# A change to a kernel

A Trainium2 kernel in raw Bass. Each change is traced through the code before it is run; then its result is given, and at the end why.

## The inputs

From the reference program:

~~~python
D_MODEL = 1024
BATCH = 1
SEQ = 512
DEPTH = 1
D_MIX = D_MODEL
HEAD_DIM = 64
RWKV_WIDTH = D_MIX // 2
SB_WIDTH = D_MIX - RWKV_WIDTH
RWKV_HEADS = RWKV_WIDTH // HEAD_DIM
SB_HEADS = SB_WIDTH // HEAD_DIM
DECAY_LORA = 64
ICLR_LORA = 64
SHIFT_COLS = 3 * RWKV_WIDTH + DECAY_LORA + ICLR_LORA
RWKV_COLS = SHIFT_COLS + RWKV_WIDTH
SB_COLS = 4 * SB_WIDTH
IN_COLS = RWKV_COLS + SB_COLS
Q_BLOCK = 128
NORM_EPS = 1e-6
GN_EPS = 64e-5
N_MIXERS = 4
CHUNK = 64
CONV_K = 5
PLE_DIM = 256
GDN_QK_HEADS = 8
GDN_V_HEADS = 16
GDN_HEAD_DIM = 128
GDN_KEY_WIDTH = GDN_QK_HEADS * GDN_HEAD_DIM
GDN_VAL_WIDTH = GDN_V_HEADS * GDN_HEAD_DIM
GDN_CONV_CH = 2 * GDN_KEY_WIDTH + GDN_VAL_WIDTH
GDN_IN = GDN_CONV_CH + GDN_VAL_WIDTH + 4 * GDN_V_HEADS
M2_D_INNER = 2 * D_MODEL
M2_HEAD_DIM = 64
M2_HEADS = M2_D_INNER // M2_HEAD_DIM
M2_GROUPS = 4
M2_HEADS_PER_GROUP = M2_HEADS // M2_GROUPS
M2_STATE = 128
M2_CONV_CH = M2_D_INNER + 2 * M2_GROUPS * M2_STATE
HG_EXPAND = 128
GLA_HEADS = 4
def setup_inputs(seed=0):
    out = dict(first_inputs(seed))
    for name, value in second_inputs(seed + 1).items():
        if name != "x":
            out[name + "_2"] = value
    return out
def setup_inputs(seed=0):
    import zlib
    import numpy as np
    out = dict(_drawn_inputs(seed))
    spreads = {}
    factors = {'decay_w2': 3.48,
     'k_k': 6.434,
     'k_a': 4.229,
     'rwkv_ln_w': 4.797,
     'rwkv_ln_b': 7.968,
     'sb_norm_g': 4.571,
     'gdn_norm_w_2': 5.218,
     'moe_b_group_2': 140.477,
     'moe_b_router_2': 18.805}
    for name, (base, spread) in spreads.items():
        noise = np.random.default_rng([zlib.crc32(name.encode()), seed]).standard_normal(out[name].shape)
        drawn = base * np.exp(spread * noise) if base else spread * noise
        out[name] = jnp.asarray(drawn.astype(out[name].dtype))
    for name, factor in factors.items():
        out[name] = (out[name] * factor).astype(out[name].dtype)
    return out
~~~

## The kernel

This version passes the check below. Parts that the changes do not touch are left out, as marked.

~~~python
from contextlib import ExitStack
import math
import numpy as np
import concourse.bass as bass
from concourse import mybir
F32 = mybir.dt.float32
BF16 = mybir.dt.bfloat16
U8 = mybir.dt.uint8
U32 = mybir.dt.uint32
I32 = mybir.dt.int32
ALU = mybir.AluOpType
ACT = mybir.ActivationFunctionType
X_AXIS = mybir.AxisListType.X
P = 128
SEQ, D = 512, 1024
NT = SEQ // P
ND = D // P
HD = 64
# ... lines 19 to 34 left out
class Steps:
# ... lines 36 to 40 left out
    def step(self, name=None):
        self.k += 1
        if name is not None:
            self.names[name] = self.k
        n, self.owed = 1 + self.owed, 0
        return self.sem, self.unit * n
    def skip(self, name):
        self.k += 1
        self.names[name] = self.k
        self.owed += 1
# ... lines 51 to 57 left out
    def at(self, name, i=None):
        if "steps" in self.names or "per iteration" in self.names:
            return self.sem, self.value(self.names[name], i)
        return self.sem, self.value(self.names.get(name, 1), i)
# ... lines 62 to 79 left out
def build(nc, a, out, book):
    ctx = ExitStack()
    def sb(name, shape, dt=F32):
# ... lines 83 to 110 left out
    ps = ctx.enter_context(nc.psum_tensor("ps", [P, 8, 512], F32))
# ... lines 112 to 185 left out
        for name, at, n in PARAMS:
# ... lines 187 to 205 left out
        act.activation(rstd, rstd, ACT.Exp, scale=-0.5).then_inc(*su_act.step("rstd"))
# ... lines 207 to 213 left out
    def _(pool):
# ... lines 215 to 217 left out
        def keep(out_, in_, pattern, op, base, mult):
            link(pool.affine_select(out=out_, in_=in_, pattern=pattern, compare_op=op, fill=0.0, base=base,
                                    channel_multiplier=mult))
        link(pool.memset(ones[:], 1.0))
        keep(GE[:], ones[:], [[-1, P]], ALU.is_ge, 0, 1)
        keep(ident[:], GE[:], [[1, P]], ALU.is_ge, 0, -1)
# ... lines 224 to 226 left out
        pool.memset(mixraw[:, :, 0:1], 0.0).then_inc(*su_pool.step())
# ... lines 228 to 230 left out
        keep(LE[:], ones[:], [[1, P]], ALU.is_ge, 0, -1)
        keep(LT[:], ones[:], [[1, P]], ALU.is_gt, 0, -1)
        keep(GT[:], ones[:], [[-1, P]], ALU.is_gt, 0, 1)
        keep(pairs[:, 0:HD], ones[:, 0:HD], [[0, HD]], ALU.is_gt, HD, -1)
        keep(pairs[:, HD:P], ones[:, HD:P], [[0, HD]], ALU.is_ge, -HD, 1)
# ... lines 236 to 239 left out
        for lv in range(LEVELS - 1):
# ... lines 241 to 246 left out
            src = ones[:].rearrange("p (b h r) -> p b h r", h=2, r=half)[:, :, 0, :]
            pat = [[-2 * half, blocks], [0, half]]
            neg = [[2 * half, blocks], [0, half]]
            keep(low, src, pat, ALU.is_ge, -half, 1)
            keep(low, low, neg, ALU.is_gt, 2 * half, -1)
            keep(up, src, pat, ALU.is_ge, 0, 1)
            keep(up, up, neg, ALU.is_gt, half, -1)
# ... lines 254 to 339 left out
    mixraw = take(3, SEQ + 1)
    loraraw = take(SEQ + 1)
    gpair = take(SEQ)
# ... lines 343 to 379 left out
    TRI = sum(WID)
# ... lines 381 to 386 left out
    qk = xflat[:, 2 * TRI:2 * TRI + 2 * SEQ].rearrange("p (j t) -> p j t", j=2)
# ... lines 388 to 399 left out
    rw_pe, rw_dve, rw_act, rw_pool = steps("rwkv_products"), steps("rwkv_vector"), steps("rwkv_scalar"), steps("rwkv_pool")
# ... lines 401 to 419 left out
    BASE = 4
# ... lines 421 to 467 left out
    def _(sp):
# ... lines 469 to 480 left out
        def body(n, last):
            for s in (rw_in, rw2_in, sb_in):
                s.begin(n)
            sp.wait_ge(*rw_pe.at("decay a", n - 1))
# ... lines 485 to 487 left out
            sp.wait_ge(*rw_pe.at("projected", n - 1))
# ... lines 489 to 509 left out
    def _(pe):
# ... lines 511 to 516 left out
        for j in range(4):
            for k in range(ND):
                mm = pe.matmul(ps[:, FIRST[j], :], wq[:, k, j, :], hT[:, k, :], start=(k == 0), stop=(k == ND - 1))
            mm.then_inc(*lo_pe.step(f"proj {j}"))
# ... lines 521 to 523 left out
            mm = pe.matmul(ps[:, 1 + h, :], ones[:], gate[:, 512 * h:512 * h + 512], start=True, stop=True)
        mm.then_inc(*lo_pe.step("gate rows"))
        pe.wait_ge(sb0_in, 64)
        for j in range(2):
            for k in range(ND):
                mm = pe.matmul(ps[:, 5 + j, :], wsb[:, k, j, :], hT[:, k, :], start=(k == 0), stop=(k == ND - 1))
            mm.then_inc(*lo_pe.step(f"sb {j}"))
        lo_pe.close()
        NEXT = [(wsb, 0, "sb q"), (wsb, 1, "sb k"), (wq, 0, "proj 0"), (wq, 1, "proj 1"), (wq, 2, "proj 2"), (wq, 3, "projected")]
        KEPT = ["sb q", "sb k", "raw 0", "raw 1"]
        def next_products(n, lo, hi):
            for s in range(lo, hi):
                i, k = s // ND, s % ND
                w, j, name = NEXT[i]
                if k == 0 and i >= 2:
                    pe.wait_ge(*rw_act.at(KEPT[i - 2], n))
# ... lines 540 to 547 stand in the diff
            pe.wait_ge(*lo_act.end())
            pe.wait_ge(*lo_dve.end())
            pe.wait_ge(*lo_pool.end())
            pe.wait_ge(*rw_act.at("sb k", n - 1))
            for j in range(NT):
                for h in range(2):
                    r = slice(h * HD, h * HD + HD)
                    pe.matmul(ZP[h][:, OFF[j]:OFF[j] + WID[j]], qk[r, 1, j * P:(j + 1) * P], qk[r, 0, j * P:SEQ], start=(j < 3), stop=False)
            for h in range(2):
                for j in range(NT):
                    mm = pe.matmul(ZP[h][:, OFF[j]:OFF[j] + P], mask_by[:], mask_of[:], start=False, stop=(j != 1))
                mm.then_inc(*rw_pe.step(f"sb z {h}"))
            pe.wait_ge(*rw_dve.at("var eps", n - 1))
            pe.wait_ge(*rw_act.at("raw 3", n - 1))
            pe.wait_ge(*rw2_in.at("in", n))
            for j in range(2):
                r = slice(j * HD, j * HD + HD)
                mm = pe.matmul(ps[:, 7 - j, :], w2a2[r, :], lora[r, :], start=True, stop=True)
                mm.then_inc(*rw_pe.step("decay a"))
# ... lines 567 to 599 left out
            for c in range(NT):
# ... lines 601 to 605 left out
                for j, src in enumerate((BK[:, 0, cs], BK[:, 1, cs], rkv[:, 2, cs])):
                    mm = pe.transpose(ps[:, 7 - c % 2, j * P:(j + 1) * P], src, ident[:])
# ... lines 608 to 631 left out
            def among_levels(lo, hi):
                if not last:
                    next_products(n, lo, hi)
                    return
                if lo == 0:
                    pe.wait_ge(o1_in, 16 * ND)
                for e in range(12 * lo // AMONG, 12 * hi // AMONG):
                    mixed_part(pe, 5 + e // 6, e % 6, e % 6 + 1)
                for s in range(lo, hi):
                    if s % ND == ND - 1:
                        rw_pe.skip(NEXT[s // ND][2])
            def attended(js):
                for j in js:
                    for h in range(2):
                        r = slice(h * HD, h * HD + HD)
                        mm = pe.matmul(ps[r, 7, j * P:SEQ], vtok[:, j, r], wt[:, h, OFF[j]:OFF[j] + WID[j]], start=(j == 0),
                                       stop=(j == NT - 1))
                return mm
            def straight(h, k):
                return ps[:, 1 + 2 * h, k * HD:(k + 1) * HD]
            def crossed(h, k):
                return ps[:, 2 + 2 * h, k * HD:(k + 1) * HD]
            pe.wait_ge(*rw_act.at(f"tok {NT - 1}", n))
            attended((0, 1))
            attended((2, 3)).then_inc(*rw_pe.step("sb O"))
            if not last:
                pe.wait_ge(*sb_in.at("in", n))
# ... lines 659 to 665 stand in the diff
                    pe.wait_ge(*rw_dve.at("based" if lv == BASE else f"T {h} {lv - 1}", n))
                    pe.nop().then_inc(admitted, 1)
                    if not top and not joined:
                        for k in range(2):
                            for q, o in (HALF, HALF[::-1]):
                                pe.matmul(straight(h, k)[q, :], N_[q, h, k, q], TTc[q, h, k, :], start=True, stop=True)
                                mm = pe.matmul(crossed(h, k)[o, :], N_[q, h, k + 2, q], TTc[q, h, k + 2, :], start=True, stop=True)
                    else:
                        for c in range(NT):
                            if top:
                                mm = pe.matmul(straight(h, c)[HALF[0], :], N_[HALF[1], h, c, HALF[0]], TTc[HALF[1], h, c, :], start=True, stop=True)
                                continue
                            for to, of in (QUARTER[0:2], QUARTER[2:4]):
                                mm = pe.matmul(straight(h, c)[to, QB:HD], N_[of, h, c, to], TTc[of, h, c, QB:HD], start=True, stop=True)
                    mm.then_inc(*rw_pe.step(f"V {h} {lv}"))
# ... lines 681 to 693 stand in the diff
                        pe.wait_ge(*rw_dve.at(f"turned {h} {lv}", n))
                    pe.nop().then_inc(admitted, 1)
                    if not top and not joined:
                        for k in range(2):
                            for q, o in (HALF, HALF[::-1]):
                                pe.matmul(straight(h, k + 2)[q, :], Xc[q, 0, h, k, :], Vc[q, h, k, :], start=True, stop=True)
                                mm = pe.matmul(crossed(h, k + 2)[o, :], Xc[q, 1, h, k + 2, :], Vc[q, h, k + 2, :], start=True, stop=True)
                    else:
                        for c in range(NT):
                            if top:
                                mm = pe.matmul(crossed(h, c)[HALF[0], :], Tc[HALF[0], h, c, :], Vc[HALF[0], h, c, :], start=True, stop=True)
                                continue
                            for to in QUARTER[::2]:
# ... lines 707 to 716 stand in the diff
            pe.wait_ge(*rw_dve.at("sb sums eps", n))
            def fill(c, slot):
                at = 4 * c + slot
                if last:
                    for s in range(SLOT[at], SLOT[at + 1]):
                        if s % ND == ND - 1:
                            rw_pe.skip(NEXT[s // ND][2])
                    for e in range(12 * at // 16, 12 * (at + 1) // 16):
                        mixed_part(pe, 3 + e // 6, e % 6, e % 6 + 1)
                else:
                    next_products(n, SLOT[at], SLOT[at + 1])
            for c in range(NT):
                cs = slice(c * P, c * P + P)
                if c:
                    pe.wait_ge(*rw_act.at(f"RU {c - 1}", n))
                for h in range(2):
# ... lines 733 to 750 left out
                    pe.matmul(ps[:, 2, 0:P], tok[:, c, 1, :], tok[:, c, 2, :], start=True, stop=False)
                pe.wait_ge(*rw_act.at(f"U {c}", n))
                if c < NT - 1:
                    pe.matmul(ps[:, 2, 0:P], tok[:, c, 0, :], U, start=False, stop=True).then_inc(*rw_pe.step(f"S1 {c}"))
                fill(c, 2)
                for part in range(2):
                    for h in range(2):
                        r = slice(h * HD, h * HD + HD)
                        of = tok[:, c, 2, r] if part else U[:, r]
                        mm = pe.matmul(ps[r, 7, cs], of, Q[:, h, c, 2 * part + 1, :], start=(c == 0 and part == 0), stop=(part == 1),
                                       skip_group_check=True)
                mm.then_inc(*rw_pe.step(f"Y {c}"))
                fill(c, 3)
            if last:
                mixed_part(pe, 0, 0, 1)
# ... lines 766 to 772 stand in the diff
            pe.matmul(ps[:, 7, :], pairs[:], ysq, start=True, stop=True).then_inc(*rw_pe.step("var"))
            if last:
# ... lines 775 to 781 stand in the diff
    def _(act):
        def link(ins, name=None):
            ins.then_inc(*S.step(name))
            act.wait_ge(*S.last())
        after(act, SETUP[:2])
        S = lo_act
        act.wait_ge(*su_pool.at("edges"))
        act.wait_ge(*lo_pe.at("z"))
        link(act.activation(loraraw[:, 1:SEQ + 1], ps[:, 2, :], ACT.Copy), "z")
        act.wait_ge(*lo_dve.at("clamped"))
        link(act.activation(tmp2[0:HD, 0, :], tmp2[0:HD, 0, :], ACT.Exp, scale=-2.0))
        link(act.activation(tmp2[0:HD, 0, :], tmp2[0:HD, 0, :], ACT.Ln, bias=1.0))
        link(act.activation(tmp2[0:HD, 0, :], tmp2[0:HD, 0, :], ACT.Exp, scale=-1.0), "exp")
        for j in range(4):
            act.wait_ge(*lo_pe.at(f"proj {j}"))
            act.activation(mixraw[:, j, 1:SEQ + 1] if j < 3 else gpair, ps[:, FIRST[j], :], ACT.Copy).then_inc(*lo_act.step())
        QSCALE = (HD ** -0.5, 1.0)
        for j in range(2):
            act.wait_ge(*lo_pe.at(f"sb {j}"))
            act.activation(qk[:, j, :], ps[:, 5 + j, :], ACT.Copy, scale=QSCALE[j]).then_inc(*lo_act.step())
# ... lines 802 to 805 left out
        def body(n, last):
# ... lines 807 to 849 left out
                    of = QUARTER[(r + 2 * swap) % 4]
                    act.activation(into[QUARTER[r], swap], ps[of, 4:6, :].rearrange("p b (c t) -> p (b c) t", c=NT)[:, :, of].rearrange("p m (h c) -> p m h c", h=2),
                                   ACT.Copy).then_inc(*rw_act.step("packed"))
            for h in range(2):
                act.activation(N_[:, h, :, :].rearrange("p c t -> p (c t)"), ps[:, 4 + h, :], ACT.Copy)\
                   .then_inc(*rw_act.step(f"N {h}"))
            act.wait_ge(*rw_dve.at("sb g clamped", n))
            link(act.activation(sgs, sgs, ACT.Exp, scale=-1.0))
            link(act.activation(sgs, sgs, ACT.Ln, bias=1.0))
            link(act.activation(sgs, sgs, ACT.Exp, scale=-1.0), "sb sigmoid")
            act.wait_ge(*rw_pe.at("sb O", n))
            act.activation(osb, ps[:, 7, :], ACT.Copy).then_inc(*rw_act.step("sb O"))
            act.activation(osq, ps[:, 7, :], ACT.Square).then_inc(*rw_act.step("sb O^2"))
            act.wait_ge(*rw_dve.at("T16", n))
            for q in range(2):
                act.activation(spread_rw[q].rearrange("p (c h r) -> p c h r", c=16, h=2)[:, :, 1, :],
                               T16[:, 0:256].rearrange("p (c r) -> p c r", c=16), ACT.Copy,
                               scale=lane[:, 9 + 2 * q:10 + 2 * q]).then_inc(*rw_act.step(f"spread {q}"))
            for lv in range(BASE, LEVELS):
                for h in range(2):
                    q = HALF[0] if lv == LEVELS - 1 else slice(0, P)
                    act.wait_ge(*rw_pe.at(f"V {h} {lv}", n))
                    if lv < LEVELS - 2:
                        act.activation(Vc[:, h, :, :].rearrange("p (g c) t -> p g (c t)", g=2), ps[:, 1 + 2 * h:3 + 2 * h, 0:P], ACT.Copy)\
                           .then_inc(*rw_act.step(f"V {h} {lv}"))
                    else:
                        act.activation(Vc[q, h, :, :].rearrange("p c t -> p (c t)"), ps[q, 1 + 2 * h, 0:NT * HD], ACT.Copy)\
                           .then_inc(*rw_act.step(f"V {h} {lv}"))
                    if lv == LEVELS - 1:
                        act.wait_ge(*rw_pe.at(f"T {h} {lv}", n))
                        act.activation(Tc[q, h, :, :].rearrange("p c t -> p (c t)"), ps[q, 2 + 2 * h, 256:512], ACT.Copy)\
                           .then_inc(*rw_act.step(f"T {h} {lv}"))
            act.wait_ge(*rw_dve.at("sb sums eps", n))
            link(act.activation(osq, osq, ACT.Ln))
            act.activation(osq, osq, ACT.Exp, scale=-0.5).then_inc(*rw_act.step("sb rstd"))
            def keep(i, name):
                if last:
                    return rw_act.skip(name)
                act.wait_ge(*rw_pe.at(("sb q", "sb k", "proj 0", "proj 1", "proj 2", "projected")[i], n))
                src = ps[:, 5 + i % 2, :]
                if i < 2:
                    act.activation(qk[:, i, :], src, ACT.Copy, scale=QSCALE[i]).then_inc(*rw_act.step(name))
                elif i < 5:
                    act.activation(mixraw[:, i - 2, 1:SEQ + 1], src, ACT.Copy).then_inc(*rw_act.step(name))
                else:
                    act.activation(gpair, src, ACT.Copy).then_inc(*rw_act.step(name))
            keep(0, "sb q")
            act.wait_ge(*rw_dve.at("silu g", n))
            for c in range(NT):
                act.wait_ge(*rw_pe.at(f"RU {c}", n))
                act.activation(RU, ps[:, 0, 0:P], ACT.Copy).then_inc(*rw_act.step(f"RU {c}"))
                act.wait_ge(*rw_pe.at(f"U {c}", n))
                if c:
                    act.wait_ge(*rw_pe.at(f"Y {c - 1}", n))
                act.activation(U, ps[:, 1, 0:P], ACT.Copy).then_inc(*rw_act.step(f"U {c}"))
                if c < NT - 1:
                    keep(c + 1, ("sb k", "raw 0", "raw 1")[c])
            act.wait_ge(*rw_pe.at(f"Y {NT - 1}", n))
            act.activation(ysb, ps[:, 7, :], ACT.Copy).then_inc(*rw_act.step("Y"))
            keep(4, "raw 2")
            act.wait_ge(*rw_dve.at("Y dev", n))
            act.activation(ysq, ysb, ACT.Square).then_inc(*rw_act.step("Y dev^2"))
            act.wait_ge(*rw_dve.at("var eps", n))
            link(act.activation(ysq, ysq, ACT.Ln))
            act.activation(ysq, ysq, ACT.Exp, scale=-0.5).then_inc(*rw_act.step("rstd"))
            keep(5, "raw 3")
# ... lines 916 to 955 left out
    def _(dve):
# ... lines 957 to 983 left out
        def body(n, last):
# ... lines 985 to 988 left out
            dve.wait_ge(*rw_pe.at("decay a", n))
# ... lines 990 to 1001 left out
            for j in (1, 0, 2):
# ... lines 1003 to 1005 left out
                link(dve.tensor_tensor(rkv[:, j, :], mixraw[:, j, 0:SEQ], mixraw[:, j, 1:SEQ + 1], ALU.subtract))
                link(dve.scalar_tensor_tensor(out=rkv[:, j, :], in0=rkv[:, j, :], scalar=pc[:, j:j + 1],
                                              in1=mixraw[:, j, 1:SEQ + 1], op0=ALU.mult, op1=ALU.add),
# ... lines 1009 to 1012 left out
            dve.tensor_scalar(sg, gpair, -LNCLAMP, None, ALU.max).then_inc(*rw_dve.step("g clamped"))
# ... lines 1014 to 1047 left out
            link(dve.tensor_tensor(sg, sg, gpair, ALU.mult), "silu g")
# ... lines 1049 to 1066 left out
            for lv in range(BASE, LEVELS):
                for h in range(2):
# ... lines 1069 to 1074 left out
                    elif lv < LEVELS - 1:
# ... lines 1076 to 1082 left out
                if lv == BASE:
# ... lines 1084 to 1263 left out
    last = Stage(steps("last_head_products"), steps("last_head_vector"), steps("last_head_scalar"),
                 ago=Stage(loop.pe, loop.dve, loop.act, LOOPS - 1))
# ... lines 1266 to 1281 left out
    ORDER = (1, 0, 2, 3)
# ... lines 1283 to 1289 left out
    def _(sp):
# ... lines 1291 to 1305 left out
        sp.wait_ge(*first.pe.at("projected"))
# ... lines 1307 to 1319 left out
        with sp.Fori(0, LOOPS - 1) as i:
# ... lines 1321 to 1323 left out
            sp.wait_ge(*loop.pe.at("projected", i))
# ... lines 1325 to 1334 left out
    def _(pe):
# ... lines 1336 to 1350 left out
        def project(s, j, half):
            k0 = PLACE[j]
            if half == 0:
                if k0 == 0:
                    pe.wait_ge(gq0_in, 48)
                if k0 == 1 and s.ago:
                    pe.wait_ge(*gd_in.at("in", loads_of(s.ago)))
                    pe.wait_ge(*s.ago.act.at(f"T 1 {LEVELS - 1}", s.ago.i))
                if k0 == 2 and not s.ago:
                    pe.wait_ge(*s.dve.at(f"conv {ORDER[0]}", s.i))
                if k0 == 2 and s.ago:
                    pe.wait_ge(*s.ago.dve.at(f"T 1 {LEVELS - 1}", s.ago.i))
                if k0 == 3:
                    pe.wait_ge(*s.dve.at(f"conv {ORDER[1]}", s.i))
            for k in range(4 * half, 4 * half + 4):
                mm = pe.matmul(ps[:, bank_of(s, j), :], wg[:, k, j * P:(j + 1) * P], hT[:, k, :], start=(k == 0), stop=(k == ND - 1))
            if half:
# ... lines 1368 to 1373 stand in the diff
            if ks[0] == 0:
                pe.wait_ge(*gd_in.at("in", loads_of(s)))
                pe.wait_ge(*s.dve.at("qk masked", s.i))
            j = ORDER[0]
            for k in ks:
                mm = pe.matmul(ps[:, 6, :], wg[:, k, j * P:(j + 1) * P], hT[:, k, :], start=(k == 0), stop=(k == ND - 1))
            if ks[-1] == ND - 1:
                mm.then_inc(*s.pe.step("next k"))
        def z_part(s, t, ks=range(ND)):
            if t == 0 and ks[0] == 0:
                pe.wait_ge(*(gz_in.at("in", loads_of(s.ago)) if s.ago else (gz0_in, 16)))
                pe.wait_ge(*s.act.at("norm ln 0", s.i))
                pe.wait_ge(*s.act.at("norm ln 1", s.i))
            if t == 2 and ks[0] == 0 and s.ago:
                pe.wait_ge(*s.dve.at(f"o {NT - 1}", s.i))
            for k in ks:
                mm = pe.matmul(ps[:, 4 if t < 2 else 1, 256 * (t % 2):256 * (t % 2) + 256], hT[:, k, t * P:(t + 1) * P],
                               wz[:, k, :], start=(k == 0), stop=(k == ND - 1))
            if t % 2 and ks[-1] == ND - 1:
# ... lines 1393 to 1418 left out
        def state_update(s, st):
            cc = blocks(st)
            pe.wait_ge(*s.dve.at(f"v'd {st}", s.i))
            if st:
                pe.wait_ge(*s.act.at(f"qS {st}", s.i))
            for d in range(2):
                mm = pe.matmul(ps[:, 2, 256 * d:256 * d + 256], ktok[:, cc[d], :], fl(vnd[:, 2 * d:2 * d + 2, :]), start=True, stop=True)
            mm.then_inc(*s.pe.step(f"dS {st}"))
# ... lines 1427 to 1436 left out
        def norm(s, j):
            pe.wait_ge(*s.act.at(f"square {j}", s.i))
# ... lines 1439 to 1473 left out
        def y_columns(s, ago):
            kind = "ago " if ago else ""
            if ago and s.i == 0:
                for e in range(2):
                    s.pe.skip(f"ago o^T {e}")
# ... lines 1479 to 1484 left out
        def levels(s, scan):
            for lv in range(BASE, LEVELS):
                top, joined = lv == LEVELS - 1, lv == LEVELS - 2
                for st in range(3):
                    if st < 2:
                        g = st
                        pe.wait_ge(*s.dve.at("based" if lv == BASE else f"T {g} {lv - 1}", s.i))
                        if scan and lv == BASE and g == 0:
# ... lines 1493 to 1499 left out
                        elif joined:
# ... lines 1501 to 1508 left out
                                    mm = pe.matmul(small(3 * g, m)[q, :], Nn[q, d, k, q], TTgc[q, d, k, :], start=True, stop=True)
                        mm.then_inc(*s.pe.step(f"V {g} {lv}"))
                        if top:
                            pe.wait_ge(*s.act.at(("k tokens", "v tokens 3")[g], s.i))
                            pe.nop().then_inc(admitted, 1)
                            for m in PAIRED:
                                q = HALF[m // 4]
                                d, k = mat(m, g)
                                mm = pe.matmul(small((4, 7)[g], m)[q, :], TTgc[q, d, k, :], ident[q, q], start=True, stop=True)
                            mm.then_inc(*s.pe.step(f"Tt {g} {lv}"))
                    if st == 0 and joined:
                        next_k(s, range(2, 3))
                    if st < 2 and top:
                        next_k(s, range(4 + st, 5 + st))
                    if st:
# ... lines 1524 to 1532 stand in the diff
                        if not top:
                            pe.wait_ge(*s.dve.at("based" if lv == BASE else f"turned {g} {lv}", s.i))
                        pe.nop().then_inc(admitted, 1)
                        for m in PAIRED:
                            d, k = mat(m, g)
                            if joined:
                                for to, own, _, cols in across(m):
                                    mm = pe.matmul(small(3 * g + 2, m)[to, cols], Tgc[to, d, k, own], Vgc[to, g, m, cols], start=True, stop=True)
                            else:
                                for q in (HALF[m // 4],) if top else HALF:
                                    mm = pe.matmul(small(3 * g + 2, m)[q, :], Tgc[q, d, k, :], Vgc[q, g, m, :], start=True, stop=True)
                        mm.then_inc(*s.pe.step(f"T {g} {lv}"))
                if lv == BASE:
                    next_k(s, range(0, 2))
            next_k(s, range(6, ND))
            if s.i == LOOPS - 1:
                s.pe.settle(pe)
        k_, q_, v0, v1 = ORDER
        s = first
        gates()
        project(s, k_, 0)
        project(s, k_, 1)
        gate_sums()
        project(s, q_, 0)
        project(s, q_, 1)
        norm(s, k_)
# ... lines 1559 to 1561 left out
        norm(s, q_)
# ... lines 1563 to 1574 left out
        for i in range(LOOPS):
            s = turn_of(i)
            s.pe.begin(i)
            project(s, q_, 0)
            solved(s, 0)
            project(s, q_, 1)
            state_update(s, 0)
# ... lines 1582 to 1587 left out
            state_update(s, 1)
            norm(s, k_)
            attended(s, 1)
            state_products(s, 2)
            norm(s, q_)
            project(s, v1, 0)
            solved(s, 2)
            k_squares(s)
            state_update(s, 2)
            project(s, v1, 1)
            state_products(s, 3)
            attended(s, 2)
            k_q_products(s)
            solved(s, 3)
            z_part(s, 0, range(4))
            attended(s, 3)
            z_part(s, 0, range(4, ND))
            z_part(s, 1)
            z_part(s, 2)
            k_tokens(s)
            z_part(s, 3)
# ... lines 1609 to 1639 stand in the diff
        y_columns(s, False)
        s.pe.close()
    @runs("scalar")
    def _(act):
        def link(ins, S, name=None):
            ins.then_inc(*S.step(name))
            act.wait_ge(*S.last())
        after(act, OUT1)
        S = ab_act
        def gates():
            act.wait_ge(*ab_pe.at("ab"))
            link(act.activation(ab.rearrange("p t c -> p (t c)"), ps[:, 0, 0:256], ACT.Copy), S, "ab")
            act.wait_ge(*ab_dve.at("arguments"))
            link(act.activation(abt[:, :, 0:32], abt[:, :, 0:32], ACT.Abs), S)
            link(act.activation(abt, abt, ACT.Exp, scale=-1.0), S)
            link(act.activation(abt, abt, ACT.Ln, bias=1.0), S)
# ... lines 1656 to 1668 left out
        def centre(s, j):
            if s.ago and PLACE[j] == 0:
                act.wait_ge(*s.ago.pe.at("next k", s.ago.i))
            else:
                act.wait_ge(*s.pe.at("projected" if PLACE[j] == 3 else f"proj {j}", s.i))
# ... lines 1674 to 1681 left out
        def square(s, j):
            act.wait_ge(*s.dve.at(f"silu {j}", s.i))
            act.activation(ctmp[j], cv[:, j, :], ACT.Square).then_inc(*s.act.step(f"square {j}"))
# ... lines 1685 to 1688 left out
        def decay(s, c):
            if c == 0:
                act.wait_ge(*(gr_in.at("in", s.i) if s.ago else (gr_in.sem, 32)))
                act.wait_ge(*s.dve.at("columns", s.i))
            at = XD[:, :, c * P:c * P + P]
            for b in range(4):
                act.activation(at[:, b, :], at[:, b, :], ACT.Abs, bias=pcg[:, 0, c, b:b + 1]).then_inc(*s.act.step(f"abs {c}"))
            act.wait_ge(*s.act.last())
            act.activation(at, at, ACT.Exp, scale=-1.0).then_inc(*s.act.step(f"D {c}"))
# ... lines 1698 to 1720 left out
        def keep_v_tokens(s, c, d):
            act.wait_ge(*s.pe.at("v tokens", s.i))
            for b in (2 * d, 2 * d + 1):
                at = 256 * (c // 2) + P * (b % 2)
                act.activation(vtb[:, c, b, :], ps[:, (7, 1, 1, 7)[c], at:at + P], ACT.Copy, scale=pcg[:, 1, c, b:b + 1]).then_inc(*s.act.step(f"v tokens {c}"))
# ... lines 1726 to 1745 left out
        def o_rsqrt(s):
            act.wait_ge(*s.dve.at("o sums", s.i))
            link(act.activation(rsn, rsn, ACT.Ln, scale=1.0 / P, bias=neps[:, 0:1]), s.act)
            act.activation(rsn, rsn, ACT.Exp, scale=-0.5).then_inc(*s.act.step("o rstd"))
        def keep_y(s, e, ago):
            if ago and s.i == 0:
                return s.act.skip(f"ago y {e}")
# ... lines 1753 to 1756 left out
        def levels(s, scan):
            act.wait_ge(*s.dve.at("unit 0", s.i))
            if scan:
                act.wait_ge(*s.pe.at(f"qS {NT - 1}", s.i))
            act.activation(qkc, cv[:, 0:2, :], ACT.Copy).then_inc(*s.act.step("q k"))
            keep_z(s, 0)
            if scan:
                o_square(s)
            spread_T(s)
            act.wait_ge(*s.pe.at("k tokens", s.i))
            act.activation(ktok.rearrange("p c t -> p (c t)"), ps[:, 4, :], ACT.Copy).then_inc(*s.act.step("k tokens"))
            keep_z(s, 1)
            for lv in range(BASE, LEVELS):
                for g in range(2):
                    act.wait_ge(*s.pe.at(f"V {g} {lv}", s.i))
                    act.activation(Vgc[:, g, :, :].rearrange("p m t -> p (m t)"), ps[:, 3 * g, :], ACT.Copy).then_inc(*s.act.step(f"V {g} {lv}"))
                    if lv == LEVELS - 1:
                        act.wait_ge(*s.pe.at(f"Tt {g} {lv}", s.i))
                        act.activation(Tgc[:, :, 4 * g:4 * g + 4, :], ps[:, (4, 7)[g], :].rearrange("p (d m t) -> p d m t", d=2, m=4), ACT.Copy)\
# ... lines 1776 to 1786 stand in the diff
                    keep_v_tokens(s, c, d)
        k_, q_, v0, v1 = ORDER
        s = first
        gates()
        centre(s, k_)
# ... lines 1792 to 1804 stand in the diff
        decay(s, 3)
        sigmoid(s, v0)
        for d in range(2):
            compact(s, d)
        centre(s, v1)
        levels(s, False)
        s.act.close()
        act.wait_ge(*s.act.end())
        loop.act.credit(act)
        for i in range(LOOPS):
            s = turn_of(i)
            s.act.begin(i)
            centre(s, k_)
            keep_v(s, 0)
            sigmoid_z(s, 0)
            centre(s, q_)
            sigmoid(s, k_)
# ... lines 1822 to 1824 left out
            sigmoid(s, q_)
            scaled_q(s, 1)
            square(s, k_)
            sigmoid_z(s, 2)
            keep_v(s, 1)
            decay(s, 0)
            square(s, q_)
            centre(s, v0)
            rsqrt(s, k_)
            decay(s, 1)
            scaled_q(s, 2)
            rsqrt(s, q_)
            sigmoid(s, v0)
            decay(s, 2)
            decay(s, 3)
# ... lines 1840 to 1861 left out
        o_rsqrt(s)
# ... lines 1863 to 1874 left out
    def _(dve):
# ... lines 1876 to 1910 left out
        def taps_of(s):
            if s.ago:
                dve.wait_ge(*s.dve.last())
            src = tapsof.rearrange("p n w j -> p n (w j)")[:, next_head(s, 1), :].rearrange("p a c -> p (a c)")
            link(dve.tensor_scalar(taps.rearrange("p w j -> p (w j)"), src, 1.0, None, ALU.mult), s.dve, "taps")
        def columns(s):
# ... lines 1917 to 1919 left out
            src = pre[:, 0:3, :, :].rearrange("p q t (d h) -> p (q t d) h", d=2)[:, :, two]
            link(dve.tensor_scalar(pcg[:, 0:3, :, :].rearrange("p q t (d e) -> p (q t d) e", d=2), src, 1.0, None, ALU.mult), s.dve, "columns")
        def scan_columns(s, scan):
            if scan:
                dve.wait_ge(*s.act.at(f"qS {NT - 1}", s.i))
            src = pre[:, 3:7, :, :].rearrange("p q t (d h) -> p (q t d) h", d=2)[:, :, next_head(s, 2)]
            dve.tensor_scalar(pcg[:, 3:7, :, :].rearrange("p q t (d e) -> p (q t d) e", d=2), src, 1.0, None, ALU.mult)\
               .then_inc(*s.dve.step("scan columns"))
        def convolve(s, j):
            raw = ps[:, bank_of(s, j), :]
            dve.wait_ge(*s.act.at(f"centre {j}", s.i))
            for w in (1, 3, 0, 4):
                off = w - TAPS // 2
                to = slice(max(0, -off), SEQ - max(0, off))
                of = slice(max(0, off), SEQ - max(0, -off))
                link(dve.scalar_tensor_tensor(out=cv[:, j, to], in0=raw[:, of], scalar=taps[:, w, j:j + 1], in1=cv[:, j, to],
                                              op0=ALU.mult, op1=ALU.add), s.dve, f"conv {j}" if w == TAPS - 1 else None)
            dve.tensor_scalar(ctmp[j], cv[:, j, :], -LNCLAMP, None, ALU.max).then_inc(*s.dve.step(f"clamped {j}"))
# ... lines 1938 to 1944 left out
        def masked_qk(s):
            dve.wait_ge(*s.pe.at("k q", s.i))
            for d, m in ((0, LE), (1, GE)):
                dve.tensor_tensor(qkm[:, :, d, :], ps[:, 6, :].rearrange("p (c t) -> p c t", c=NT), repeat(m[:], NT), ALU.mult)\
                   .then_inc(*s.dve.step("qk masked"))
# ... lines 1950 to 1980 left out
        def output(s, st):
# ... lines 1982 to 1985 left out
            elif s.i != 0:
                dve.wait_ge(*s.pe.at("ago o^T 1", s.i))
            for d in range(2):
# ... lines 1989 to 1991 left out
                elif st < NT // 2:
# ... lines 1993 to 2012 left out
        def gate_ago(s):
            if s.i == 0:
                s.dve.skip("ago normed")
                s.dve.skip("ago gated")
# ... lines 2017 to 2026 left out
        def attention(s, c, of):
            dve.wait_ge(*of.act.at(f"D {c}", of.i))
            dve.wait_ge(*of.dve.at("qk masked", of.i))
# ... lines 2030 to 2032 left out
        def masked(lv):
# ... lines 2034 to 2036 left out
        def put_blocks(s, g, lv):
            mine = slice(4 * g, 4 * g + 4)
            hold(dve).then_inc(*s.dve.step())
            dve.copy_predicated(TTgc[:, :, mine, :], masked(lv), tiles4(ps[:, 3 * g + 2, :])).then_inc(*s.dve.step(f"T {g} {lv}"))
# ... lines 2041 to 2044 left out
        k_, q_, v0, v1 = ORDER
# ... lines 2046 to 2052 left out
            invert16(dve, s.dve, N16, prod16, V16)
            for q in range(2):
                dve.tensor_scalar(spread[q].rearrange("p (c h r) -> p c h r", c=16, h=2)[:, :, 0, :], T16[:, 0:256].rearrange("p (c r) -> p c r", c=16),
                                  lane[:, 8 + 2 * q:9 + 2 * q], None, ALU.mult).then_inc(*s.dve.step("spread"))
            dve.wait_ge(*s.dve.at("spread", s.i))
            for q in range(2):
                dve.wait_ge(*s.act.at(f"spread {q}", s.i))
                dve.transpose(X16[:, q, :, :, :], spread[q].rearrange("p (c h m) -> p c h m", c=16, h=2)).then_inc(*s.dve.step("X"))
            dve.wait_ge(*s.dve.at("X", s.i))
            for d, (to, of) in enumerate(((TTgc, Tgc), (Tgc, TTgc))):
                dve.transpose(to[:, d, :, :].rearrange("p m t -> p (m t)"), of[:, d, :, :].rearrange("p m t -> p (m t)")).then_inc(*s.dve.step("based"))
        def levels(s, scan):
            convolve(s, v1)
            scan_columns(s, scan)
            for lv in range(BASE, LEVELS):
                for g in range(2):
# ... lines 2069 to 2075 stand in the diff
                        q = HALF[d]
                        dve.tensor_copy(TTg[q, d, 4 * g:4 * g + 4, HALF[1 - d]], tiles4(ps[:, 3 * g + 2, :])[q, d, :, :]).then_inc(*s.dve.step(f"T {g} {lv}"))
                if lv == BASE:
                    if scan:
                        o_mean(s)
                    attention(s, 0, s)
                if lv == BASE + 1:
                    for c in (3, 1, 2):
                        attention(s, c, s)
        s = first
        taps_of(s)
        gate_arguments()
        gate_logs()
        convolve(s, k_)
        gate_sums()
# ... lines 2091 to 2098 stand in the diff
        dve.wait_ge(*ab_pool.end())
        for d in range(2):
            triangle(s, d)
        silu(s, v0)
        base_rows(s)
        base_blocks(s)
        masked_qk(s)
        levels(s, False)
        s.dve.close()
        dve.wait_ge(*s.dve.end())
        loop.dve.credit(dve)
        for i in range(LOOPS):
            s = turn_of(i)
            s.dve.begin(i)
            taps_of(s)
            gate_ago(s)
# ... lines 2115 to 2117 left out
            convolve(s, k_)
            state(s, 0)
            convolve(s, q_)
            residual(s, 1)
            output(s, 0)
            silu(s, k_)
            decayed_v(s, 1)
            silu(s, q_)
# ... lines 2126 to 2128 left out
            convolve(s, v0)
            residual(s, 2)
            unit(s, k_)
            decayed_v(s, 2)
            unit(s, q_)
# ... lines 2134 to 2221 left out
    o2_in = [sem(f"out2_weights_in{s}") for s in range(3)]
# ... lines 2223 to 2236 left out
    def first_part(pe, bank, lo, hi):
        t, h = bank // 2, bank % 2
        for k in range(lo, hi):
            pe.matmul(ps[:, bank, :], yT[:, k, t * P:(t + 1) * P], ring[0][:, k, 512 * h:512 * h + 512], start=(k == 0), stop=False)
# ... lines 2241 to 2264 left out
    def _(sp):
# ... lines 2266 to 2272 left out
        sp.wait_ge(*loop.pe.at("projected", LOOPS - 1))
        for c in range(4):
# ... lines 2275 to 2281 left out
            sp.dma_start(ring[c % 3], w_out2[:, 4 * c:4 * c + 4, :]).then_inc(o2_in[c % 3], 16)
# ... lines 2283 to 2306 left out
    def _(pe):
# ... lines 2308 to 2334 left out
        for c in range(4):
            pe.wait_ge(o2_in[c % 3], 16 * (c // 3 + 1))
# ... lines 2337 to 2427 left out
        for at, base, step in ((64, 0, 24), (0, 8, 24), (32, 16, 24), (96, 96, 8)):
            pool.iota(slot_rank[:, at:at + 32].rearrange("p (e j) -> p e j", j=4), [[1, 8], [step, 4]], base=base, channel_multiplier=0,
                      allow_small_or_imprecise_dtypes=True).then_inc(*o2_pool.step())
        for at, base in ((0, 0), (32, 8)):
# ... lines 2432 to 2651 left out
    def _(pool):
        def column(dst, src, S, made=None):
            pool.tensor_tensor(spare2[:, 0:1], ones[:, 0:1], ones[:, 0:1], ALU.mult).then_inc(*S.step())
            pool.tensor_copy(icol[:, dst:dst + 1], src).then_inc(*S.step())
# ... lines 2656 to 2659 left out
        def gather(b, src, S, then):
            column(b, src, S)
# ... lines 2662 to 2664 left out
        def scatter(b, src, S, made, then):
            column(2 + b, src, S, made)
# ... lines 2667 to 2837 left out
    def _(pe):
# ... lines 2839 to 2848 left out
        for t in range(NT):
# ... lines 2850 to 2853 left out
            mm.then_inc(*fin_pe.step(f"proj {t}"))
        def turn_x(t):
            pe.wait_ge(*fin_dve.at(f"x3 {t}" if t else "x3 0 half"))
            pe.wait_ge(*fin_act.at(f"xT {t - 1}" if t else f"proj {NT - 1}"))
# ... lines 2858 to 2882 left out
    def _(act):
# ... lines 2884 to 2890 left out
        for t in range(NT):
            act.wait_ge(*fin_pe.at(f"proj {t}"))
            act.activation(pproj[:, t, :].rearrange("p (h c) -> p h c", h=2), ps[:, 2 * t:2 * t + 2, :], ACT.Copy)\
               .then_inc(*fin_act.step(f"proj {t}"))
# ... lines 2895 to 3001 left out
~~~

## The check

Each version is built for the chip and then run in the instruction-level simulator with its race detector on. The run must end, and the outputs must be finite and agree with the reference within bounds. A version can fail by a data race, a semaphore race, a deadlock, NaN or inf, wrong values, a read of memory that it has not written, or a refusal by the build. The simulator fills memory that was never written with NaN and refuses most reads of bytes that still belong to an earlier tile.

## Change 1, to the kernel above

~~~diff
--- before.py
+++ after.py
@@ -540,8 +540,8 @@
                 mm = pe.matmul(ps[:, 5 + i % 2, :], w[:, k, j, :], hT[:, k, :], start=(k == 0), stop=(k == ND - 1))
                 if k == ND - 1:
                     mm.then_inc(*rw_pe.step(name))
-        AMONG = 16
-        SLOT = [16, 18, 19, 20, 22, 24, 25, 26, 28, 30, 31, 32, 34, 36, 37, 38, 40]
+        AMONG = 20
+        SLOT = [20, 22, 23, 24, 26, 28, 29, 30, 32, 34, 35, 36, 38, 40, 41, 42, 44]
         rw_pe.credit(pe)
         def body(n, last):
             rw_pe.begin(n)
@@ -659,7 +659,7 @@
             pe.wait_ge(*rw_dve.at(f"Q 1 {NT - 1}", n))
             for h in range(2):
                 pe.wait_ge(*rw_act.at(f"N {h}", n))
-            among_levels(0, 9)
+            among_levels(0, 13)
             for lv in range(BASE, LEVELS):
                 top, joined = lv == LEVELS - 1, lv == LEVELS - 2
                 for h in range(2):
@@ -681,13 +681,13 @@
                     if top:
                         flipped(h, f"T {h} {lv}")
                 if lv == BASE:
-                    among_levels(9, 10)
+                    among_levels(13, 14)
                 if joined:
                     pe.wait_ge(*rw_act.at("sb O^2", n))
                     pe.matmul(ps[:, 0, :], pairs[:], osq, start=True, stop=True).then_inc(*rw_pe.step("sb O sums"))
-                    among_levels(12, 13)
+                    among_levels(16, 17)
                 if top:
-                    among_levels(14, 15)
+                    among_levels(18, 19)
                 for h in range(2):
                     pe.wait_ge(*rw_act.at(f"T {h} {lv}" if top else f"V {h} {lv}", n))
                     if joined:
@@ -707,10 +707,10 @@
                                 mm = pe.matmul(crossed(h, c)[to, QB:HD], Tc[to, h, c, 0:QB], Vc[to, h, c, QB:HD], start=True, stop=True)
                     mm.then_inc(*rw_pe.step(f"TT {h} {lv}"))
                 if lv == BASE:
-                    among_levels(10, 12)
+                    among_levels(14, 16)
                 if joined:
-                    among_levels(13, 14)
-            among_levels(15, AMONG)
+                    among_levels(17, 18)
+            among_levels(19, AMONG)
             for h in range(2):
                 pe.wait_ge(*rw_dve.at(f"T {h} {LEVELS - 1}", n))
                 pe.wait_ge(*rw_pool.at(f"TT {h}", n))
@@ -766,7 +766,7 @@
             pe.wait_ge(*rw_act.at("Y", n))
             pe.matmul(ps[:, 7, :], pairs[:], ysb, start=True, stop=True).then_inc(*rw_pe.step("mean"))
             if not last:
-                next_products(n, 40, 44)
+                next_products(n, 44, 48)
             else:
                 mixed_part(pe, 0, 1, 3)
             pe.wait_ge(*rw_act.at("Y dev^2", n))
@@ -775,7 +775,6 @@
                 rw_pe.skip("projected")
                 rw_pe.settle(pe)
             else:
-                next_products(n, 44, 48)
                 rw_pe.close()
         pairs_loop(pe, body)
     @runs("scalar")
@@ -1368,6 +1367,11 @@
                 mm.then_inc(*s.pe.step("projected" if k0 == 3 else f"proj {j}"))
         def next_k(s, ks):
             if s.i == LOOPS - 1:
+                if ks[0] == 0:
+                    pe.wait_ge(o2_in[0], 16)
+                    pe.wait_ge(*s.dve.at("qk masked", s.i))
+                if ks[-1] < 4:
+                    first_part(pe, 6, ks[0], ks[-1] + 1)
                 if ks[-1] == ND - 1:
                     s.pe.skip("next k")
                 return
@@ -1524,9 +1528,9 @@
                         g = st - 1
                         if joined:
                             if g == 0:
+                                next_k(s, range(3, 4))
+                            else:
                                 v_tokens(s)
-                            else:
-                                next_k(s, range(3, 4))
                         pe.wait_ge(*s.act.at(f"T {g} {lv}" if top else f"V {g} {lv}", s.i))
                         if scan and lv == BASE and g == 0:
                             pe.wait_ge(*s.act.at(f"qS {NT - 1}", s.i))
@@ -1609,31 +1613,29 @@
             levels(s, True)
             s.pe.close()
         s = last
-        pe.wait_ge(o2_in[0], 16)
-        first_part(pe, 6, 0, 2)
         solved(s, 0)
-        first_part(pe, 6, 2, 3)
+        first_part(pe, 5, 0, 1)
+        state_update(s, 0)
         y_columns(s, True)
-        state_update(s, 0)
         attended(s, 0)
         state_products(s, 1)
-        first_part(pe, 6, 3, 4)
+        first_part(pe, 5, 1, 2)
         solved(s, 1)
-        first_part(pe, 5, 0, 1)
+        first_part(pe, 5, 2, 3)
         state_update(s, 1)
         attended(s, 1)
         state_products(s, 2)
-        first_part(pe, 5, 1, 3)
+        first_part(pe, 5, 3, 4)
         solved(s, 2)
-        first_part(pe, 5, 3, 4)
+        first_part(pe, 7, 0, 1)
         state_update(s, 2)
         attended(s, 2)
         state_products(s, 3)
-        first_part(pe, 7, 0, 1)
+        first_part(pe, 7, 1, 2)
         solved(s, 3)
-        first_part(pe, 7, 1, 2)
+        first_part(pe, 7, 2, 3)
         attended(s, 3)
-        first_part(pe, 7, 2, 4)
+        first_part(pe, 7, 3, 4)
         first_part(pe, 0, 0, 4)
         pe.wait_ge(*s.act.at(f"qS {NT - 1}"))
         first_part(pe, 2, 0, 4)
@@ -1776,11 +1778,12 @@
                            .then_inc(*s.act.step(f"T {g} {lv}"))
                     if g == 1 and lv == BASE:
                         sigmoid(s, 3)
-                    if lv == BASE + 1:
-                        for d in range(2):
-                            keep_v_tokens(s, 3 * g, d)
-                    if g == 1 and lv == BASE + 1 and scan:
-                        o_rsqrt(s)
+                    if lv == BASE + 1 and g == 1:
+                        for c in (0, 3):
+                            for d in range(2):
+                                keep_v_tokens(s, c, d)
+            if scan:
+                o_rsqrt(s)
             place_T(s)
             for c in (1, 2):
                 for d in range(2):
@@ -1792,13 +1795,13 @@
         gate_rows_out()
         sigmoid(s, k_)
         gate_sums()
+        square(s, k_)
         centre(s, q_)
-        square(s, k_)
         rsqrt(s, k_)
         decay(s, 0)
-        decay(s, 1)
         sigmoid(s, q_)
         square(s, q_)
+        decay(s, 1)
         centre(s, v0)
         decay(s, 2)
         rsqrt(s, q_)
@@ -2069,7 +2072,7 @@
                     dve.wait_ge(*s.pe.at(f"T {g} {lv}", s.i))
                     if lv < LEVELS - 1:
                         put_blocks(s, g, lv)
-                        if lv == BASE and g == 0:
+                        if lv == BASE and g == 1:
                             silu(s, v1)
                         continue
                     for d in range(2):
@@ -2091,8 +2094,8 @@
         columns(s)
         silu(s, k_)
         gate_factors()
+        convolve(s, q_)
         unit(s, k_)
-        convolve(s, q_)
         silu(s, q_)
         convolve(s, v0)
         unit(s, q_)
~~~

### Trace

1. The diff in order, without judgement:
 - RWKV PE: `AMONG` 16→20, and every `SLOT` entry rises by 4 (16..40 becomes 20..44).
 - `among_levels` ranges: (0,9)→(0,13), (9,10)→(13,14), (12,13)→(16,17), (14,15)→(18,19), (10,12)→(14,16), (13,14)→(17,18), (15,AMONG)→(19,AMONG). These are matmuls into banks 5 and 6.
 - RWKV PE tail: `next_products(n, 40, 44)` becomes (44,48), and the later (44,48) goes.
 - GDN PE: `next_k` on the final turn now waits on `o2_in[0]` and "qk masked", and runs `first_part(pe, 6, ...)`. `v_tokens` and `next_k(3,4)` change places.
 - Last head PE: `first_part` bank 6 is removed, banks 5 and 7 are respread, and `y_columns` moves after `state_update`.
 - GDN ACT: `keep_v_tokens` for c=0,3 moves to g=1, and `o_rsqrt` moves after the levels. In the first head, `square`, `centre` and `decay` move.
 - GDN DVE: `silu(s, v1)` moves to g=1, and `convolve(q_)` moves before `unit(k_)`.

2. Coverage of the 48 RWKV steps. `NEXT` has six entries and ND = 1024//128 = 8, so s runs over 0..47. Levels: 0-12, 13, 14-15, 16, 17, 18, 19. Slots: 20-43. Tail: 44-47. No step is missed or repeated. The order depends on LEVELS, whose definition is left out. Old ranges 9 | 10-11 | 12 | 13 | 14 | 15 are consecutive if BASE=4, joined=5 and top=6, so LEVELS=7 fits. In any case the joined level precedes the top one by `lv == LEVELS - 2` against `LEVELS - 1`.

3. What does each step wait on? The line is `if k == 0 and i >= 2: pe.wait_ge(*rw_act.at(KEPT[i - 2], n))`.
 - s=0: i=0, bank 5, no wait.
 - s=8: i=1, bank 6, no wait.
 - s=16: i=2, k=0, bank 5, waits for `KEPT[0]` = "sb q" of iteration n.
 - s=24: i=3, waits for "sb k". Its slot is `SLOT[4]`=26 > 24, so it falls in `SLOT[3]`..`SLOT[4]` (24..26), that is `fill(0, 3)`.
 Before the change s=16 was first issued in `fill(0, 0)`, after all the levels. Now `among_levels(16, 17)` issues it inside the joined level.

4. Who posts "sb q" of iteration n? On ACT it is `keep(0, "sb q")`, whose `not last` branch waits PE "sb q" and copies bank 5 into `qk[:, 0, :]`. That call stands after the complete loop `for lv in range(BASE, LEVELS)`, and after `act.wait_ge(*rw_dve.at("sb sums eps", n))`. The diff touches no line of the RWKV ACT body.

5. Run iteration n=0, not last, with LEVELS=7.
 - PE, lv=4: "V 0 4", "V 1 4", steps 13, then the T products, then steps 14-15. Step 15 has k=7 and posts "sb k". ACT takes V 0 4 and V 1 4.
 - PE, lv=5: "V 0 5" and "V 1 5". Then `if joined:` waits "sb O^2", which ACT issued before its level loop, and posts "sb O sums". Then `among_levels(16, 17)` calls `next_products(n, 16, 17)`, which waits for ACT "sb q".
 - ACT: copies V 0 5 and V 1 5, then at lv=6 stops at `act.wait_ge(*rw_pe.at(f"V {h} {lv}", n))` with h=0.
 - PE would post "V 0 6" only in the next trip of its `lv` loop, behind the wait it stands on.

6. Could that PE wait be met by something else? `rw_act.at(name, i)` gives the count of the named step, and `names` holds the number recorded by `step`. ACT's level steps "V 0 6", "T 0 6", "V 1 6", "T 1 6" and later "sb rstd" precede "sb q" in its stream, so the semaphore is several increments short. The `at("sb q", n)` value is for the same iteration, not n-1, so `credit` for an earlier turn would not cover it. The body of `value` is left out, but a value low enough to pass would let step 16 overwrite bank 5 before its copy, which the wait exists to stop.

7. Could `last` hide the wait? In the `last` branch `among_levels` runs `mixed_part` and returns, with no such wait. For the others it goes through `next_products`. RWKV_HEADS = 512//64 = 8 gives four pairs, and `pairs_loop` passes `last` to the body. The refills in `sp` and all of `next_products` serve pairs that are not last, so a turn with `last` false exists. The stop occurs in the first.

8. Does PE queue order help? The Trainium skill lets the tensor queue pull only LDWEIGHTS ahead, while matmuls start and complete in program order. "V 0 6" therefore cannot pass the stalled matmul. ACT is strict FIFO, so `keep(0, ...)` cannot pass its V wait either. The cycle is PE(step 16) → ACT "sb q" → ACT copy of V 0 6 → PE "V 0 6" → PE(step 16).

9. The GDN side, briefly. On the final turn `next_k` ranges are 0-1, 2, 3, 4, 5, 6-7; `if ks[-1] < 4` gives bank 6 k = 0,1 then 2 then 3, complete with start at k=0. `ring[0]` is loaded after `sp.wait_ge(*loop.pe.at("projected", LOOPS - 1))`, and `project(s, v1, 1)` posts that before `levels`, so the `o2_in[0]` wait looks satisfiable, though some `sp` lines are left out. Bank 5 gets k 0,1,2,3, and bank 7 likewise.

10. Bank 5 now starts directly after `solved(s, 0)`, and `y_columns` comes after `state_update`; the body of `solved`, part of `y_columns` and bank 5's readers are left out, so neither is judged. Moving `keep_v_tokens(0)` to g=1 leaves its `v tokens` wait behind ACT's two V copies. PE posts both before `v_tokens`, now in g=1, so no cycle shows there. `silu(s, v1)` and `o_rsqrt` keep their own waits as far as printed.

11. Weighing: the cycle of step 8 depends on no timing, is met in the first RWKV pair, and precedes all GDN code. The possible bank questions of step 10 come later and are unproved. The forecast is that PE and ACT of the RWKV stage stop on each other and the run hangs.

Verdict before the run: it deadlocks (chance of passing: 3 in 100).

### Result

The version deadlocked.

~~~text
DeadlockException: Deadlock detected!
simulate(): machine quiescent with 13 timeline(s) still parked — deadlock:
  Core 0: PE waits for ACT, ACT waits for PE.
  The program has branches, so an instruction said to be still to come may never run.
  Core 0: PE is stuck at I-965 (Matmult, kernel.py:540): rwkv_scalar (Sem121) is 120 and must be >= 127. ACT I-9201 (Activation, kernel.py:809) adds 1 on each pass of its loop, and ACT is stuck in that loop at I-9370; 138 more instructions would add to it.
  Core 0: ACT is stuck at I-9370 (Activation, kernel.py:875): rwkv_products (Sem119) is 95 and must be >= 98. PE I-672 (Matmult, kernel.py:558) adds 1 on each pass of its loop, and PE is stuck in that loop at I-965; 118 more instructions would add to it.
  Core 0: DVE is stuck at I-6190 (TensorCopy, kernel.py:140): rwkv_products (Sem119) is 95 and must be >= 96. PE I-672 (Matmult, kernel.py:558) adds 1 on each pass of its loop, and PE is stuck in that lo
~~~

## Trying a fix

Steps 5 and 8 found it. PE stops at `rwkv_scalar` 120 of 127, the seventh later increment being "sb q"; ACT stops at `rwkv_products` 95 of 98, "V 0 6". DVE's cut line follows. The bank 5 copy must precede the top level.

~~~diff
--- before.py
+++ after.py
@@ -865,4 +865,15 @@
                                T16[:, 0:256].rearrange("p (c r) -> p c r", c=16), ACT.Copy,
                                scale=lane[:, 9 + 2 * q:10 + 2 * q]).then_inc(*rw_act.step(f"spread {q}"))
+            def keep(i, name):
+                if last:
+                    return rw_act.skip(name)
+                act.wait_ge(*rw_pe.at(("sb q", "sb k", "proj 0", "proj 1", "proj 2", "projected")[i], n))
+                src = ps[:, 5 + i % 2, :]
+                if i < 2:
+                    act.activation(qk[:, i, :], src, ACT.Copy, scale=QSCALE[i]).then_inc(*rw_act.step(name))
+                elif i < 5:
+                    act.activation(mixraw[:, i - 2, 1:SEQ + 1], src, ACT.Copy).then_inc(*rw_act.step(name))
+                else:
+                    act.activation(gpair, src, ACT.Copy).then_inc(*rw_act.step(name))
             for lv in range(BASE, LEVELS):
                 for h in range(2):
@@ -879,19 +890,9 @@
                         act.activation(Tc[q, h, :, :].rearrange("p c t -> p (c t)"), ps[q, 2 + 2 * h, 256:512], ACT.Copy)\
                            .then_inc(*rw_act.step(f"T {h} {lv}"))
+                if lv == LEVELS - 2:
+                    keep(0, "sb q")
             act.wait_ge(*rw_dve.at("sb sums eps", n))
             link(act.activation(osq, osq, ACT.Ln))
             act.activation(osq, osq, ACT.Exp, scale=-0.5).then_inc(*rw_act.step("sb rstd"))
-            def keep(i, name):
-                if last:
-                    return rw_act.skip(name)
-                act.wait_ge(*rw_pe.at(("sb q", "sb k", "proj 0", "proj 1", "proj 2", "projected")[i], n))
-                src = ps[:, 5 + i % 2, :]
-                if i < 2:
-                    act.activation(qk[:, i, :], src, ACT.Copy, scale=QSCALE[i]).then_inc(*rw_act.step(name))
-                elif i < 5:
-                    act.activation(mixraw[:, i - 2, 1:SEQ + 1], src, ACT.Copy).then_inc(*rw_act.step(name))
-                else:
-                    act.activation(gpair, src, ACT.Copy).then_inc(*rw_act.step(name))
-            keep(0, "sb q")
             act.wait_ge(*rw_dve.at("silu g", n))
             for c in range(NT):
~~~

"sb q" now directly follows "V 1 5", so its count is 121 instead of 127; PE has posted step 7 and both V products before step 16 waits. Steps 24, 32 and 40 wait on copies whose inputs PE posts earlier. The earlier write of `qk` is safe after the z products unless left-out code shares its bytes. GDN banks 5 and 6, and the `o2_in[0]` load, may hide a second fault. Chance of passing: 66 in 100.

The patched version failed with a data race.

~~~text
PsumBankConflict: PSUM bank conflict (core 0): DVE READ(ps) and the earlier PE WRITE(ps) both use PSUM bank 7, partitions 0-31, and nothing orders them: the earlier instruction is PE instruction #435 and engine DVE is only synchronized with PE instructions through #434. Two engines may not access one 2048-byte PSUM bank within the same 32-partition quadrant at the same time, reads included and whether or not their bytes overlap (here partitions 0-127 on PE and 0-127 on DVE): the bank is one single-ported RAM per partition and the hardware does not arbitrate. On trn2 the NEFF runs to completion and NRT reports TRAINIUM_NC_ERROR_TYPE_PSUM_COLLISION (NRT_EXEC_COMPLETED_WITH_ERR, code 1004), a colliding read can return corrupted data and a colliding Activation or DVE write is mostly dropped; measured for every pairing of a PE write, an Activation read or write and a DVE read or write in one block, clean across quadrants and across banks. Order the two with a semaphore wait, or put them on different banks. (neuron-cc's scheduler fences such pairs, in a pass concourse does not run; Tile se
~~~

### A second try, on top of the first

The deadlock is gone; a second fault it hid now shows. The cut message prints no source line, so the match is likely. Change 1 posts "projected" in `next_products(n, 44, 48)`, before "var". The `last` body still numbers "var" first, then calls `rw_pe.skip("projected")`; `names` keeps one number per name. If it is the `last` body's, "var" is one too low elsewhere: the "projected" increment (PE through #434) releases the DVE read of bank 7 while #435, the "var" matmul, writes it. Both bodies must number "projected" between "mean" and "var". Moving the skip keeps the new product order, which moving step 47 back would undo. The other skips already match their posts. "var" then pays the owed count, leaving `settle` nothing to pay.

~~~diff
--- before.py
+++ after.py
@@ -770,10 +770,8 @@
             else:
                 mixed_part(pe, 0, 1, 3)
+                rw_pe.skip("projected")
             pe.wait_ge(*rw_act.at("Y dev^2", n))
             pe.matmul(ps[:, 7, :], pairs[:], ysq, start=True, stop=True).then_inc(*rw_pe.step("var"))
-            if last:
-                rw_pe.skip("projected")
-                rw_pe.settle(pe)
-            else:
+            if not last:
                 rw_pe.close()
         pairs_loop(pe, body)
~~~

Both bodies now number "mean", "projected", "var", so DVE's wait for "var" counts the matmul that writes bank 7. In the last body "var" adds two, as other steps after a skip do. The body of `settle` is left out; dropping its call assumes that it only posts owed increments. The later GDN changes, bank 5 in the last head and the `o2_in[0]` wait, rest on left-out code and could still fail. Chance of passing: 77 in 100.

The patched version passed the check.

The pass confirms both patches together in the simulator; no chip ran the patched version. Both cure their faults. "Both bodies must number" is too narrow: they need one common order, and posting step 47 after "var" in both would also do. Which body's number stands in `names`, what `settle` does and which wait guards DVE's read were guesses at left-out lines; the pass fits them. Given up: PE's joined T products now stand behind the bank 5 copy. `keep(0, "sb q")` could also follow the `BASE` copies, as far as the printed lines show; that was not run.

## Why change 1 failed

The rule of the deadlock is that a wait may move earlier on one engine only if the other engine can reach its increment first. Before the change s=16 was first issued in `fill(0, 0)`, behind PE's wait on "sb sums eps", after all the level products. ACT could therefore reach `keep(0, "sb q")`.

The rule comes from the code's waits. The Trainium skill adds that matmuls stay in program order and ACT is strict FIFO. No timing breaks the cycle, so a chip would hang too.

The second fault has its own rule: two bodies that share step names must give each name that is waited for the same number, skips included. Before the change "projected" came after "var" in both bodies. The Trainium skill's PSUM page forbids two engines in one bank and quadrant at the same time, so the wait for "var" has to cover that matmul.

The trace in hindsight. The forecast was right for the first run. Steps 3 to 5 decided it, and step 8 closed the cycle. The trace missed the second fault: step 1 lists the moved (44,48) call, but step 2 checks only that each product is issued once, not that "projected" keeps its place against "var" in both bodies. Step 1 also has a slip, which does not bear on either fault: only `keep_v_tokens` for c=0 moves to g=1, since the old `3 * g` already took c=3 there. Step 2 inferred LEVELS=7 from the printed ranges, as its definition is left out. Steps 9 and 10 left bank 5, its readers and some `sp` lines open. The patched version leaves the GDN edits as they were, and its pass found no fault in them.

To carry over. When products are moved earlier on one engine, take each wait they carry and find where its increment stands in the other engine's stream. If waits on the first engine's later work come before that increment, the two engines stop each other. When the named step that a moved product posts passes another step, move the matching skip in the other body too.
